# A change to a kernel

A Trainium2 kernel in Tile. Each change is traced through the code before it is run; then its result is given, and at the end why.

## The inputs

From the reference program:

~~~python
D_MODEL = 1024
BATCH = 1
SEQ = 2048
DEPTH = 1
N_META = 16
D_MIX = D_MODEL
GLA_HEADS = 4
GLA_DK = D_MIX // 4 // GLA_HEADS
GLA_DV = D_MIX // 2 // GLA_HEADS
GLA_RANK = 16
GLA_TAU = 16.0
GLA_CHUNK = 64
GLA_PAD = GLA_CHUNK - N_META
SWA_HEADS = 8
SWA_KV_HEADS = 2
SWA_GROUP = SWA_HEADS // SWA_KV_HEADS
SWA_HD = D_MIX // 2 // SWA_HEADS
SWA_WINDOW = 128
SWA_BLOCK = 128
ROPE_DIM = SWA_HD // 4
ROPE_THETA = 500000.0
D_FF = 4 * D_MODEL
EPS = 1e-5
IN_SIZES = (GLA_HEADS * GLA_DK,
            GLA_HEADS * GLA_DK,
            GLA_HEADS * GLA_DV,
            GLA_HEADS * GLA_DV,
            GLA_RANK,
            SWA_HEADS * SWA_HD,
            SWA_KV_HEADS * SWA_HD,
            SWA_KV_HEADS * SWA_HD)
D_IN = sum(IN_SIZES)
kernel_name = "hybrid_gla_swa_sink_meta_layer"
_drawn_inputs = setup_inputs
def setup_inputs(seed: int = 0) -> dict:
    key = jax.random.key(seed)
    ks = jax.random.split(key, 14)
    f32 = jnp.float32
    nrm = lambda k, shape, s: jax.random.normal(k, shape, f32) * s
    return {
        "x": nrm(ks[0], (BATCH, SEQ, D_MODEL), 1.0),
        "meta_tokens": nrm(ks[1], (N_META, D_MODEL), 1.0),
        "norm_mix_w": 1.0 + nrm(ks[2], (DEPTH, D_MODEL), 0.02),
        "w_in": nrm(ks[3], (DEPTH, D_MODEL, D_IN), D_MODEL ** -0.5),
        "w_gate_up": nrm(ks[4], (DEPTH, GLA_RANK, GLA_HEADS * GLA_DK), GLA_RANK ** -0.5),
        "b_gate": nrm(ks[5], (DEPTH, GLA_HEADS * GLA_DK), 0.1),
        "gla_norm_w": 1.0 + nrm(ks[6], (DEPTH, GLA_DV), 0.02),
        "sinks": nrm(ks[7], (DEPTH, SWA_HEADS), 1.0),
        "w_out": nrm(ks[8], (DEPTH, D_MIX, D_MODEL), D_MIX ** -0.5),
        "norm_ff_w": 1.0 + nrm(ks[9], (DEPTH, D_MODEL), 0.02),
        "w_ff1": nrm(ks[10], (DEPTH, D_MODEL, D_FF), D_MODEL ** -0.5),
        "w_ff2": nrm(ks[11], (DEPTH, D_FF, D_MODEL), D_FF ** -0.5),
        "final_norm_w": 1.0 + nrm(ks[12], (D_MODEL,), 0.02),
    }
def setup_inputs(seed=0):
    import zlib
    import numpy as np
    out = dict(_drawn_inputs(seed))
    spreads = {}
    factors = {'norm_mix_w': 3.112,
     'b_gate': 2.82,
     'gla_norm_w': 6.356,
     'sinks': 64.0,
     'norm_ff_w': 10.108,
     'final_norm_w': 8.265}
    for name, (base, spread) in spreads.items():
        noise = np.random.default_rng([zlib.crc32(name.encode()), seed]).standard_normal(out[name].shape)
        drawn = base * np.exp(spread * noise) if base else spread * noise
        out[name] = __import__('jax').numpy.asarray(drawn.astype(out[name].dtype))
    for name, factor in factors.items():
        out[name] = (out[name] * factor).astype(out[name].dtype)
    return out
~~~

## The kernel

This version passes the check below.

~~~python
import math
import numpy as np
import concourse.bass as bass
import concourse.tile as tile
from concourse import mybir
F32 = mybir.dt.float32
F32R = mybir.dt.float32r
U32 = mybir.dt.uint32
AF = mybir.ActivationFunctionType
ALU = mybir.AluOpType
PSUM = bass.MemoryType.PSUM
DRAM = bass.MemoryType.DRAM
P = 128
D = 1024
L = 2048
KT = 8
NM = 16
NB = 512
TB = L // NB
HALF = 1024
FF = 4096
EPS = 1e-5
VC = 656
VH = 328
LEVELS = (64, 32, 16, 8, 4, 2, 1)
F_SK, F_SQ, F_Q, F_K, F_R = 0, 1, 5, 7, 9
NFEAT = 13
class Layer:
    def __init__(self, tc, a, out):
        self.tc, self.nc, self.a, self.out = tc, tc.nc, a, out
    def consts(self, cp):
        nc, a = self.nc, self.a
        t = cp.tile([P, 35], F32, name="vecs", tag="vecs")
        nc.sync.dma_start(out=t, in_=a["vecs"])
        self.nmix, self.nff, self.nfin = t[:, 0:8], t[:, 8:16], t[:, 16:24]
        self.sinks, self.hsel, self.gn = t[:, 24:32], t[:, 32:34], t[:, 34:35]
        self.ones = cp.tile([P, P], F32, name="ones", tag="ones")
        nc.vector.memset(self.ones, 1.0)
        self.eps = cp.tile([P, 1], F32, name="eps", tag="eps")
        nc.vector.memset(self.eps, EPS)
        self.cp = cp
    def more_consts(self):
        nc, a, cp = self.nc, self.a, self.cp
        t = cp.tile([P, 576], F32, name="tabs", tag="tabs")
        nc.sync.dma_start(out=t, in_=a["tabs"])
        self.ident, self.smask = t[:, 0:P], t[:, P:544]
        self.csm = t[:, 544:576].rearrange("p (a n) -> p a n", a=2)
        self.lmask = cp.tile([P, len(LEVELS), 64], U32, name="lmask", tag="lmask")
        nc.sync.dma_start(out=self.lmask, in_=a["lmask"])
        self.wg = cp.tile([17, 256], F32, name="wg", tag="wg")
        nc.sync.dma_start(out=self.wg, in_=a["wg"])
        self.nsink = cp.tile([P, 8], F32, name="nsink", tag="nsink")
        nc.vector.tensor_scalar(self.nsink, self.sinks, -1.0, None, ALU.mult)
    def rsqrt(self, pool, src, n, scale, out, parts=P):
        nc = self.nc
        y = pool.tile([P, NB], F32, name="ny", tag="nt", bufs=2)[:parts, :n]
        t = pool.tile([P, NB], F32, name="nt", tag="nt", bufs=2)[:parts, :n]
        nc.scalar.activation(y, src, AF.Ln, bias=self.eps[:parts], scale=scale)
        nc.scalar.activation(y, y, AF.Exp, scale=-0.5)
        nc.vector.scalar_tensor_tensor(t, src, EPS / scale, y, ALU.add, ALU.mult)
        nc.vector.scalar_tensor_tensor(t, t, -0.5 * scale, y, ALU.mult, ALU.mult)
        nc.vector.scalar_tensor_tensor(out, t, 1.5, y, ALU.add, ALU.mult)
    def sumsq_add(self, src, acc, kt, n=NB, parts=P):
        nc = self.nc
        if kt == 0:
            nc.scalar.activation(acc, src, AF.Square)
        else:
            s = self.np_.tile([P, NB], F32, name="sq", tag="sq", bufs=2)[:parts, :n]
            nc.scalar.activation(s, src, AF.Square)
            nc.gpsimd.tensor_tensor(acc, acc, s, ALU.add)
    def rstd_bc(self, acc, n=NB):
        nc = self.nc
        ps = self.pd.tile([P, NB], F32, name="psn", tag="d")[:, :n]
        nc.tensor.matmul(ps, lhsT=self.ones, rhs=acc, start=True, stop=True)
        rb = self.np_.tile([P, NB], F32, name="rb", tag="rb", bufs=3)[:, :n]
        self.rsqrt(self.np_, ps, n, 1.0 / D, rb)
        return rb
    def rstd_tok(self, accs, n, out):
        nc = self.nc
        m = len(accs)
        ps = self.pd.tile([P, NB], F32, name="psn", tag="d")[:n, :m]
        for j, acc in enumerate(accs):
            nc.tensor.matmul(ps[:, j : j + 1], lhsT=acc, rhs=self.ones[:, :1], start=True, stop=True)
        self.rsqrt(self.np_, ps, m, 1.0 / D, out, parts=n)
    def split_w(self, src, n=1024, eng=None):
        nc, wp = self.nc, self.wp
        raw = wp.tile([P, 1024], F32, name="raw", tag="raw")[:, :n]
        nc.sync.dma_start(out=raw, in_=src)
        wh = wp.tile([P, 1024], F32R, name="wh", tag="wh")[:, :n]
        wl = wp.tile([P, 1024], F32R, name="wl", tag="wl")[:, :n]
        nc.scalar.activation(wh, raw, AF.Copy)
        (eng or nc.gpsimd).tensor_tensor(wl, raw, wh.bitcast(F32), ALU.subtract)
        return wh, wl
    def act(self, name, dt=F32R):
        return self.ap_.tile([P, NB], dt, name=name, tag="act")
    def split_scaled(self, src, w, hl):
        nc = self.nc
        h, l = hl
        nc.scalar.activation(h, src, AF.Copy, scale=w)
        nc.vector.scalar_tensor_tensor(l, src, w, h.bitcast(F32), ALU.mult, ALU.subtract)
    def mm3(self, ps, wh, wl, ah, al, first, last):
        nc = self.nc
        nc.tensor.matmul(ps, lhsT=wh, rhs=ah, start=first, stop=False)
        nc.tensor.matmul(ps, lhsT=wl, rhs=ah, start=False, stop=False)
        nc.tensor.matmul(ps, lhsT=wh, rhs=al, start=False, stop=last)
    def product(self, w, act, nk=KT, k0=0):
        wh, wl = w
        ps = self.pd.tile([P, NB], F32, name="psd", tag="d")
        for k in range(nk):
            c = slice((k0 + k) * P, (k0 + k + 1) * P)
            self.mm3(ps, wh[:, c], wl[:, c], *act(k), k == 0, k == nk - 1)
            if k % 4 == 3 and k != nk - 1:
                yield
        return ps
    def meta_prep(self, cp):
        nc = self.nc
        self.m_sk = cp.tile([P, NM], F32, name="m_sk", tag="m_sk")
        self.m_k = cp.tile([P, 2, NM], F32, name="m_k", tag="m_k")
        self.m_v = cp.tile([NM, VC], F32, name="m_v", tag="m_v")
        xm = cp.tile([P, KT, NM], F32, name="xm", tag="xm")
        nc.sync.dma_start(out=xm, in_=self.a["meta"])
        acc = cp.tile([P, NM], F32, name="macc", tag="macc")
        self.um = []
        for kt in range(KT):
            h = cp.tile([P, NM], F32R, name=f"umh{kt}", tag=f"umh{kt}")
            l = cp.tile([P, NM], F32R, name=f"uml{kt}", tag=f"uml{kt}")
            self.split_scaled(xm[:, kt, :], self.nmix[:, kt : kt + 1], (h, l))
            self.sumsq_add(xm[:, kt, :], acc, kt, NM)
            self.um.append((h, l))
        self.rbm = cp.tile([P, NM], F32, name="rbm", tag="rbm")
        nc.vector.tensor_copy(self.rbm, self.rstd_bc(acc, NM))
        self.rtm = cp.tile([NM, 1], F32, name="rtm", tag="rtm")
        self.rstd_tok([acc], NM, self.rtm)
    def rope(self, sp, raw, cs, n):
        nc = self.nc
        sw = sp.tile([P, NB], F32, name="sw", tag="sw", bufs=1)[:, :n]
        nc.vector.stream_shuffle(sw, raw, [(q + 8) % 16 if q < 16 else q for q in range(32)])
        nc.gpsimd.tensor_tensor(sw, sw, cs[:, 1, :], ALU.mult)
        nc.gpsimd.tensor_tensor(raw, raw, cs[:, 0, :], ALU.mult)
        nc.gpsimd.tensor_tensor(raw, raw, sw, ALU.add)
    def in_prep(self, blk):
        nc, a = self.nc, self.a
        acc = self.np_.tile([P, NB], F32, name="acc", tag="acc", bufs=2)
        row = []
        for kt in range(0, KT, 2):
            x = self.wp.tile([P, 1024], F32, name="x", tag="raw")
            nc.sync.dma_start(out=x, in_=a["x"][blk, :, kt : kt + 2, :].rearrange("p k c -> p (k c)"))
            for k in range(2):
                xk = x[:, k * NB : (k + 1) * NB]
                hl = self.act("uh"), self.act("ul")
                self.split_scaled(xk, self.nmix[:, kt + k : kt + k + 1], hl)
                self.sumsq_add(xk, acc, kt + k)
                row.append(hl)
        return row, acc
    def in_proj(self, hf, sp):
        nc, a = self.nc, self.a
        u, rb, accs, cs = [], [], [], []
        def prep(nb):
            row, acc = self.in_prep(2 * hf + nb)
            u.append(row)
            accs.append(acc)
        def weights(f, eng=None):
            return self.split_w(a["wf"][f].rearrange("p k c -> p (k c)"), eng=eng)
        def evac(f, nb, ps):
            st = sp.tile([P, NB], F32, name="st", tag="st", bufs=3)
            if F_Q <= f < F_K:
                nc.vector.scalar_tensor_tensor(st, ps, 0.125, rb[nb], ALU.mult, ALU.mult)
            else:
                nc.vector.tensor_tensor(st, ps, rb[nb], ALU.mult)
            if f < F_Q:
                self.rope(sp, st, cs[nb], NB)
            nc.sync.dma_start(out=self.feat[2 * hf + nb, :, f, :], in_=st)
        def meta_features(f, w):
            wh, wl = w
            ps = self.pd.tile([P, NB], F32, name="psd", tag="d")[:, :NM]
            for kt in range(KT):
                c = slice(kt * P, (kt + 1) * P)
                self.mm3(ps, wh[:, c], wl[:, c], *self.um[kt], kt == 0, kt == KT - 1)
            dst = self.m_sk if f == F_SK else self.m_k[:, f - F_K, :]
            nc.vector.tensor_tensor(dst, ps, self.rbm, ALU.mult)
            if f == F_SK:
                self.rope(sp, dst, self.csm, NM)
        def features(f):
            w = weights(f)
            for nb in range(2):
                ps = yield from self.product(w, lambda k: u[nb][k])
                evac(f, nb, ps)
                yield
            if hf == 0 and (f == F_SK or F_K <= f < F_R):
                meta_features(f, w)
                yield
        def values(ch):
            ws = []
            for k0, k1 in ((0, 3), (3, 6), (6, 8)):
                ws.append(self.split_w(a["wv"][ch, :, k0:k1, :].rearrange("p k c -> p (k c)"), (k1 - k0) * VH))
            def block(lhs, n):
                ps = self.pd.tile([P, NB], F32, name="psd", tag="d")[:n, :VH]
                for kt in range(KT):
                    ah, al = lhs(kt)
                    wh, wl = (t[:, (kt % 3) * VH : (kt % 3 + 1) * VH] for t in ws[kt // 3])
                    nc.tensor.matmul(ps, lhsT=ah, rhs=wh, start=kt == 0, stop=False)
                    nc.tensor.matmul(ps, lhsT=ah, rhs=wl, start=False, stop=False)
                    nc.tensor.matmul(ps, lhsT=al, rhs=wh, start=False, stop=kt == KT - 1)
                return ps
            if hf == 0:
                ps = block(lambda kt: self.um[kt], NM)
                nc.vector.tensor_scalar(self.m_v[:, ch * VH : (ch + 1) * VH], ps, self.rtm, None, ALU.mult)
            for j in range(8):
                c = slice((j % 4) * P, (j % 4 + 1) * P)
                ps = block(lambda kt: tuple(t[:, c] for t in u[j // 4][kt]), P)
                st = sp.tile([P, NB], F32, name="st", tag="st", bufs=3)[:, :VH]
                nc.scalar.activation(st, ps, AF.Copy, scale=rt[:, j : j + 1])
                nc.sync.dma_start(out=self.vals[8 * hf + j, :, ch * VH : (ch + 1) * VH], in_=st)
                if ch == 1:
                    self.have_v = 8 * hf + j + 1
                yield
        first = range(F_Q, F_Q + 3)
        ws = [weights(first[0], nc.vector)]
        prep(0)
        ws += [weights(f, nc.vector) for f in first[1:]]
        if hf == 0:
            self.more_consts()
        for i, f in enumerate(first):
            ps = yield from self.product(ws[i], lambda k: u[0][k])
            if i == 0:
                rb.append(self.rstd_bc(accs[0]))
            evac(f, 0, ps)
            yield
            if i == 0:
                prep(1)
                rb.append(self.rstd_bc(accs[1]))
                rt = sp.tile([P, 8], F32, name="rt", tag="rt", bufs=2)
                self.rstd_tok([accs[j // 4][:, (j % 4) * P : (j % 4 + 1) * P] for j in range(8)], P, rt)
                if hf == 0:
                    self.meta_prep(sp)
                for nb in range(2):
                    t = sp.tile([P, 2, NB], F32, name="cs", tag="cs", bufs=2)
                    nc.sync.dma_start(out=t, in_=a["cs"][2 * hf + nb])
                    cs.append(t)
        for i, f in enumerate(first):
            ps = yield from self.product(ws[i], lambda k: u[1][k])
            evac(f, 1, ps)
            if hf == 0 and f >= F_K:
                meta_features(f, ws[i])
            yield
        yield from features(F_K + 1)
        yield from values(0)
        yield from values(1)
        for f in range(F_SK, F_Q):
            yield from features(f)
        self.have_s = 8 * hf + 8
        for f in range(F_R, NFEAT):
            yield from features(f)
        self.have_r = 8 * hf + 8
    def swa_setup(self, cp):
        nc = self.nc
        self.kr = cp.tile([P, 4, 272], F32R, name="kr", tag="kr")
        self.vm = cp.tile([64, 2, P], F32R, name="vm", tag="vm")
        self.ptm = cp.tile([64, NB], F32R, name="ptm", tag="ptm")
        for c in range(4):
            nc.vector.tensor_scalar(self.ptm[:, c * P : (c + 1) * P], self.ones[:64], 0.0, None, ALU.mult)
        for c in range(2):
            nc.vector.tensor_scalar(self.vm[:, c, :], self.ones[:64], 0.0, None, ALU.mult)
    def swa_meta(self):
        self.split_keys(self.m_sk, slice(P, P + NM))
        for r in (0, 32):
            self.split_vals(self.m_v[:, 528:656], self.vm[r : r + NM], shift=r)
    def split_keys(self, src, cols):
        nc, kr = self.nc, self.kr
        lo, up = slice(0, 64), slice(64, P)
        a, b = src[lo], src[up]
        nc.scalar.activation(kr[lo, 0, cols], a, AF.Copy)
        nc.scalar.activation(kr[up, 2, cols], b, AF.Copy)
        nc.scalar.activation(kr[up, 1, cols], a, AF.Copy)
        nc.scalar.activation(kr[lo, 3, cols], b, AF.Copy)
        h0 = kr[lo, 0, cols].bitcast(F32)
        h1 = kr[up, 2, cols].bitcast(F32)
        nc.vector.tensor_tensor(kr[lo, 1, cols], a, h0, ALU.subtract)
        nc.vector.tensor_tensor(kr[up, 3, cols], b, h1, ALU.subtract)
        nc.vector.tensor_tensor(kr[up, 0, cols], a, h0, ALU.subtract)
        nc.vector.tensor_tensor(kr[lo, 2, cols], b, h1, ALU.subtract)
    def split_vals(self, src, dst, shift=0):
        nc = self.nc
        s = src.rearrange("p (a b) -> p a b", a=2)
        nc.scalar.activation(dst[:, :, 0:64], s, AF.Copy)
        if shift:
            hi = self.vm[0:NM, :, 0:64].bitcast(F32)
        else:
            hi = dst[:, :, 0:64].bitcast(F32)
        nc.vector.tensor_tensor(dst[:, :, 64:128], s, hi, ALU.subtract)
    def swa_load(self, b, sp):
        nc = self.nc
        blk, j = b // 4, b % 4
        ft = sp.tile([P, 5, P], F32, name="ft", tag="ft")
        nc.sync.dma_start(out=ft, in_=self.feat[blk, :, F_SK:F_Q, j * P : (j + 1) * P])
        vr = sp.tile([P, P], F32, name="vr", tag="vr")
        nc.sync.dma_start(out=vr, in_=self.vals[b, :, 528:656])
        return ft, vr
    def swa(self, sp):
        while not (self.have_s and self.have_v):
            yield
        self.swa_meta()
        ld = self.swa_load(0, sp)
        prev = None
        nblk = L // P
        for b in range(nblk):
            yield
            ft, vr = ld
            nc = self.nc
            cur = 0 if b % 2 else P + NM
            prv = P + NM - cur
            self.split_keys(ft[:, 0, :], slice(cur, cur + P))
            vc = sp.tile([P, 2, P], F32R, name="vc", tag="vc", bufs=2)
            self.split_vals(vr, vc)
            qs = sp.tile([P, 8, P], F32R, name="qs", tag="qs")
            lo, up = slice(0, 64), slice(64, P)
            q = ft[:, 1:5, :]
            nc.scalar.activation(qs[lo, 0:4, :], q[lo], AF.Copy)
            nc.scalar.activation(qs[up, 4:8, :], q[up], AF.Copy)
            nc.vector.tensor_tensor(qs[up, 0:4, :], q[lo], qs[lo, 0:4, :].bitcast(F32), ALU.subtract)
            nc.vector.tensor_tensor(qs[lo, 4:8, :], q[up], qs[up, 4:8, :].bitcast(F32), ALU.subtract)
            yield
            yield
            win = slice(P, 272) if b == 0 else slice(0, 272)
            off = P + NM if b % 2 == 0 else 0
            mask = self.smask[:, off + win.start : off + win.stop]
            oT = sp.tile([P, 4, P], F32, name="oT", tag="oT")
            parts = [(cur, vc)] if b == 0 else [(prv, prev), (cur, vc)]
            pk = []
            for kv in range(2):
                pk.append((yield from self.swa_scores(kv, sp, qs, win, mask)))
            if b + 1 < nblk:
                while self.have_s <= b + 1:
                    yield
                ld = self.swa_load(b + 1, sp)
            for kv in range(2):
                yield from self.swa_values(kv, sp, pk[kv], parts, oT)
            nc.sync.dma_start(out=self.mix[b // 4, :, 4:8, (b % 4) * P : (b % 4 + 1) * P], in_=oT)
            self.done_s = b + 1
            prev = vc
    def swa_scores(self, kv, sp, qs, win, mask):
        nc = self.nc
        w = win.stop - win.start
        p = sp.tile([P, 4, 272], F32, name="p", tag="p", bufs=2)
        st = sp.tile([P, 6, 4], F32, name="sst", tag="sst", bufs=2)
        m, nm, es, sm, rs = (st[:, i, :] for i in range(5))
        for g in range(4):
            ps = self.pm.tile([P, NB], F32, name="sc", tag="sx", bufs=2)[:, :w]
            qh = qs[:, 4 * kv + g, :]
            nc.tensor.matmul(ps, lhsT=qh, rhs=self.kr[:, 2 * kv, win], start=True, stop=False)
            nc.tensor.matmul(ps, lhsT=qh, rhs=self.kr[:, 2 * kv + 1, win], start=False, stop=True)
            nc.vector.tensor_tensor_reduce(p[:, g, win], ps, mask, 0.125, -1e30, ALU.add, ALU.max, m[:, g : g + 1])
            if g % 2:
                yield
        hs = slice(4 * kv, 4 * kv + 4)
        nc.vector.scalar_tensor_tensor(nm, m, -1.0, self.nsink[:, hs], ALU.mult, ALU.min)
        nc.vector.tensor_tensor(es, self.sinks[:, hs], nm, ALU.add)
        nc.scalar.activation(es, es, AF.Exp)
        for g in range(4):
            nc.scalar.activation(
                p[:, g, win], p[:, g, win], AF.Exp, bias=nm[:, g : g + 1], accum_out=sm[:, g : g + 1]
            )
        nc.vector.tensor_tensor(rs, sm, es, ALU.add)
        nc.vector.reciprocal(rs, rs)
        for g in range(4):
            nc.vector.tensor_scalar(p[:, g, win], p[:, g, win], rs[:, g : g + 1], None, ALU.mult)
        return p
    def swa_values(self, kv, sp, p, parts, oT):
        nc = self.nc
        pt = self.pm.tile([P, NB], F32, name="trm", tag="sx", bufs=2)
        for g in range(4):
            nc.tensor.transpose(pt[:NM, g * P : (g + 1) * P], p[:, g, P : P + NM], self.ident)
        nc.scalar.activation(self.ptm[0:NM, :], pt[:NM], AF.Copy)
        nc.vector.tensor_tensor(self.ptm[32 : 32 + NM, :], pt[:NM], self.ptm[0:NM, :].bitcast(F32), ALU.subtract)
        pv = None
        last = 2 * len(parts)
        jobs = [(self.vm[:48, kv, :], [self.ptm[:48, :]])]
        n = 0
        for c0, vv in parts:
            pt = self.pm.tile([P, NB], F32, name="tr", tag="sx", bufs=2)
            for g in range(4):
                nc.tensor.transpose(pt[:, g * P : (g + 1) * P], p[:, g, c0 : c0 + P], self.ident)
            ph = sp.tile([P, NB], F32R, name="ph", tag="ph")
            pl = sp.tile([P, NB], F32R, name="pl", tag="pl")
            nc.scalar.activation(ph, pt, AF.Copy)
            nc.vector.tensor_tensor(pl, pt, ph.bitcast(F32), ALU.subtract)
            jobs.append((vv[:, kv, :], [ph, pl]))
            yield
            if pv is None:
                pv = self.pm.tile([P, NB], F32, name="pv", tag="pv", bufs=1)
            for lhs, rhs in jobs:
                for r in rhs:
                    nc.tensor.matmul(pv, lhsT=lhs, rhs=r, start=n == 0, stop=n == last)
                    n += 1
            jobs = []
        ol = sp.tile([64, NB], F32, name="ol", tag="pl")
        nc.scalar.activation(ol, pv[64:P, :], AF.Copy)
        nc.vector.tensor_tensor(
            oT[64 * kv : 64 * kv + 64].rearrange("p a b -> p (a b)"), pv[0:64, :], ol, ALU.add
        )
        yield
    def log_sigmoid(self, z, out):
        nc = self.nc
        nc.scalar.activation(out, z, AF.Abs)
        nc.scalar.activation(out, out, AF.Exp, scale=-1.0)
        nc.scalar.activation(out, out, AF.Ln, bias=1.0)
        nc.vector.scalar_tensor_tensor(out, z, 0.0, out, ALU.min, ALU.subtract)
    def gla_setup(self, cp):
        nc = self.nc
        self.S = cp.tile([P, 2, 2, P], F32, name="S", tag="S")
        nc.gpsimd.memset(self.S, 0.0)
        self.qpad = cp.tile([P, 2, 2, P], F32, name="qpad", tag="qpad")
        nc.gpsimd.memset(self.qpad, 0.0)
        self.lrT = cp.tile([17, P], F32, name="lrT", tag="lrT")
        nc.vector.memset(self.lrT, 1.0)
    def gpsum(self, name):
        return self.pm.tile([P, NB], F32, name=name, tag="gl", bufs=2)
    def gates(self, gp, lr, n):
        nc = self.nc
        ps = self.gpsum("lr")
        nc.tensor.transpose(ps[:16, :n], lr, self.ident[:n, :n])
        nc.vector.tensor_copy(self.lrT[0:16, :n], ps[:16, :n])
        yield
        ps = self.gpsum("z")
        for hp in range(2):
            nc.tensor.matmul(
                ps[:, hp * n : (hp + 1) * n], lhsT=self.wg[:, hp * P : (hp + 1) * P], rhs=self.lrT[:, :n],
                start=True, stop=True,
            )
        B = gp.tile([P, 2 * P], F32, name="B", tag="B")[:, : 2 * n]
        g = gp.tile([P, 2 * P], F32, name="g", tag="g", bufs=1)[:, : 2 * n]
        self.log_sigmoid(ps[:, : 2 * n], g)
        for c in (slice(0, n), slice(n, 2 * n)):
            nc.vector.tensor_tensor_scan(B[:, c], self.ones[:, :n], g[:, c], 0.0, ALU.mult, ALU.add)
        return B.rearrange("p (a n) -> p a n", a=2)
    def decayed_keys(self, gp, B, k, n):
        nc = self.nc
        kt = gp.tile([P, 2, P], F32, name="kt", tag="kl", bufs=2)[:, :, :n]
        nc.gpsimd.tensor_tensor(kt, B[:, :, n - 1 : n].to_broadcast([P, 2, n]), B, ALU.subtract)
        nc.scalar.activation(kt, kt, AF.Exp, scale=1.0 / 16.0)
        nc.vector.tensor_tensor(kt, kt, k, ALU.mult)
        return kt
    def transpose_keys(self, gp, kt, n):
        nc = self.nc
        ps = self.gpsum("kT")
        for hp in range(2):
            nc.tensor.transpose(ps[:n, hp * P : (hp + 1) * P], kt[:, hp, :], self.ident)
        kT = gp.tile([P, 2 * P], F32, name="kT", tag="kT")[:n]
        nc.scalar.activation(kT, ps[:n, : 2 * P], AF.Copy)
        return kT
    def outer(self, kT, v, n):
        nc = self.nc
        ps = self.gpsum("kv")
        for hp in range(2):
            nc.tensor.matmul(
                ps[:, hp * 256 : (hp + 1) * 256], lhsT=kT[:, hp * P : (hp + 1) * P],
                rhs=v[:n, hp * 256 : (hp + 1) * 256], start=True, stop=True,
            )
        return ps
    def gla_load(self, b, gp):
        nc = self.nc
        qk = gp.tile([P, 4, P], F32, name="qk", tag="qk", bufs=2)
        nc.sync.dma_start(out=qk, in_=self.feat[b // 4, :, F_Q:F_R, (b % 4) * P : (b % 4 + 1) * P])
        v = gp.tile([P, 528], F32, name="v", tag="v", bufs=2)
        nc.sync.dma_start(out=v, in_=self.vals[b, :, 0:528])
        return qk, v
    def gla(self, gp):
        nc = self.nc
        while self.have_v < 1:
            yield
        ld = self.gla_load(0, gp)
        B = yield from self.gates(gp, self.m_v[:, 512:528], NM)
        kt = self.decayed_keys(gp, B, self.m_k, NM)
        yield
        kT = self.transpose_keys(gp, kt, NM)
        yield
        ps = self.outer(kT, self.m_v, NM)
        for hp in range(2):
            for h in range(2):
                r = slice(64 * h, 64 * h + 64)
                c = hp * 256 + h * P
                nc.vector.tensor_copy(self.S[r, hp, h, :], ps[r, c : c + P])
        nblk = L // P
        for b in range(nblk):
            qk, v = ld
            if b + 1 < nblk:
                while self.have_v <= b + 1:
                    yield
                ld = self.gla_load(b + 1, gp)
            yield from self.gla_chunk(b, gp, qk, v)
            self.done_g = b + 1
    def gla_level(self, li, gp, B, k):
        nc = self.nc
        s = LEVELS[li]
        nb = 64 // s
        def view(t):
            return t.rearrange("p a (n two s) -> p (a n) two s", two=2, s=s)
        Bv = view(B)
        c = Bv[:, :, 0, s - 1 : s].to_broadcast([P, 2 * nb, s])
        E = gp.tile([P, 2, P], F32, name="E", tag="E", bufs=2)
        Ev = view(E)
        nc.gpsimd.tensor_tensor(Ev[:, :, 0, :], c, Bv[:, :, 0, :], ALU.subtract)
        nc.gpsimd.tensor_tensor(Ev[:, :, 1, :], Bv[:, :, 1, :], c, ALU.subtract)
        nc.scalar.activation(E, E, AF.Exp, scale=1.0 / 16.0)
        kl = gp.tile([P, 2, P], F32, name="kl", tag="kl", bufs=2)
        nc.gpsimd.tensor_tensor(kl, k, E, ALU.mult)
        ql = gp.tile([P, 2, 2, 64], F32, name="ql", tag="ql", bufs=2)
        qv = self.qpad.rearrange("p h a (n two s) -> p h (a n) two s", two=2, s=s)
        er = Ev[:, :, 1, :].unsqueeze(1).to_broadcast([P, 2, 2 * nb, s])
        nc.vector.tensor_tensor(
            ql.rearrange("p h a (n s) -> p h (a n) s", s=s), qv[:, :, :, 1, :], er, ALU.mult
        )
        return kl, ql
    def gla_level_mm(self, li, AT, kl, ql):
        nc = self.nc
        s = LEVELS[li]
        ps = self.gpsum("lv")
        for hp in range(2):
            nc.tensor.matmul(
                ps[:, hp * P : (hp + 1) * P], lhsT=kl[:, hp, :], rhs=ql[:, :, hp, :], start=True, stop=True
            )
        av = AT.rearrange("p h (n two s) -> p h n two s", two=2, s=s)
        mk = self.lmask[:, li, :].rearrange("p (n s) -> p n s", s=s)
        nc.vector.copy_predicated(
            av[:, :, :, 1, :], mk.unsqueeze(1).to_broadcast([P, 4, 64 // s, s]),
            ps[:, :256].rearrange("p (h n s) -> p h n s", h=4, s=s),
        )
    def gla_chunk(self, b, gp, qk, v):
        nc = self.nc
        cols = slice((b % 4) * P, (b % 4 + 1) * P)
        q, k = qk[:, 0:2, :], qk[:, 2:4, :]
        B = yield from self.gates(gp, v[:, 512:528], P)
        nc.gpsimd.tensor_copy(self.qpad[0:64, 0], q[0:64])
        nc.gpsimd.tensor_copy(self.qpad[64:P, 1], q[64:P])
        qkp = gp.tile([P, 2, P], F32, name="qkp", tag="E", bufs=2)
        nc.gpsimd.tensor_tensor(qkp, q, k, ALU.mult)
        yield
        ps = self.gpsum("dg")
        for hp in range(2):
            nc.tensor.matmul(ps[:, 2 * hp : 2 * hp + 2], lhsT=qkp[:, hp, :], rhs=self.hsel, start=True, stop=True)
        dg = gp.tile([P, 4], F32, name="dg", tag="dg")
        nc.vector.tensor_copy(dg, ps[:, 0:4])
        AT = gp.tile([P, 4, P], F32, name="AT", tag="AT", bufs=1)
        for h in range(4):
            nc.gpsimd.tensor_scalar(AT[:, h, :], self.ident, dg[:, h : h + 1], 1.0, ALU.mult, ALU.mult)
        yield
        lv = [self.gla_level(0, gp, B, k)]
        yield
        for li in range(len(LEVELS)):
            if li + 1 < len(LEVELS):
                lv.append(self.gla_level(li + 1, gp, B, k))
            yield
            self.gla_level_mm(li, AT, *lv[li])
        eB = gp.tile([P, 2, P], F32, name="eB", tag="eB", bufs=1)
        nc.scalar.activation(eB, B, AF.Exp, scale=1.0 / 16.0)
        qB = gp.tile([P, 2, P], F32, name="qB", tag="qB", bufs=1)
        nc.gpsimd.tensor_tensor(qB, q, eB, ALU.mult)
        kt = self.decayed_keys(gp, B, k, P)
        yield
        kT = self.transpose_keys(gp, kt, P)
        yield
        po = self.gpsum("o")
        for h in range(4):
            c = slice(h * P, (h + 1) * P)
            nc.tensor.matmul(po[:, c], lhsT=AT[:, h, :], rhs=v[:, c], start=True, stop=False)
            nc.tensor.matmul(po[:, c], lhsT=qB[:, h // 2, :], rhs=self.S[:, h // 2, h % 2, :], start=False, stop=True)
        o = gp.tile([P, 4, P], F32, name="o", tag="o", bufs=1)
        st = gp.tile([P, 2, 4], F32, name="gst", tag="gst")
        for h in range(4):
            nc.scalar.activation(o[:, h, :], po[:, h * P : (h + 1) * P], AF.Square, accum_out=st[:, 0, h : h + 1])
        t4 = gp.tile([P, 3, 4], F32, name="t4", tag="t4")
        vv, y, t = (t4[:, i, :] for i in range(3))
        nc.vector.tensor_scalar(vv, st[:, 0, :], 1.0 / P, EPS, ALU.mult, ALU.add)
        nc.scalar.activation(y, vv, AF.Ln)
        nc.scalar.activation(y, y, AF.Exp, scale=-0.5)
        nc.vector.tensor_tensor(t, y, y, ALU.mult)
        nc.vector.scalar_tensor_tensor(t, t, -0.5, vv, ALU.mult, ALU.mult)
        nc.vector.scalar_tensor_tensor(st[:, 1, :], t, 1.5, y, ALU.add, ALU.mult)
        nc.vector.tensor_tensor(
            o, po.rearrange("p (h c) -> p h c", h=4), st[:, 1, :].unsqueeze(2).to_broadcast([P, 4, P]), ALU.mult
        )
        yield
        ps = self.outer(kT, v, P)
        for hp in range(2):
            for h in range(2):
                rr = slice(64 * h, 64 * h + 64)
                c = hp * 256 + h * P
                nc.vector.scalar_tensor_tensor(
                    self.S[rr, hp, h, :], self.S[rr, hp, h, :], eB[rr, hp, P - 1 : P], ps[rr, c : c + P],
                    ALU.mult, ALU.add,
                )
        while self.have_r <= b:
            yield
        r = gp.tile([P, 4, P], F32, name="r", tag="r")
        nc.sync.dma_start(out=r, in_=self.feat[b // 4, :, F_R:NFEAT, cols])
        rf = r.rearrange("p a b -> p (a b)")
        sg = gp.tile([P, NB], F32, name="sg", tag="sg", bufs=1)
        self.log_sigmoid(rf, sg)
        nc.scalar.activation(sg, sg, AF.Exp)
        nc.gpsimd.tensor_tensor(sg, sg, rf, ALU.mult)
        yield
        pt = self.gpsum("oT")
        for h in range(4):
            nc.tensor.transpose(pt[:, h * P : (h + 1) * P], o[:, h, :], self.ident)
        mo = gp.tile([P, 4, P], F32, name="mo", tag="o", bufs=1)
        nc.vector.scalar_tensor_tensor(mo.rearrange("p a b -> p (a b)"), pt, self.gn, sg, ALU.mult, ALU.mult)
        nc.sync.dma_start(out=self.mix[b // 4, :, 0:4, cols], in_=mo)
    def trunk(self, blks, halloc, hid_pool):
        nc, a = self.nc, self.a
        nbs = range(len(blks))
        mx = []
        for nb in nbs:
            row = []
            for kt in range(0, KT, 2):
                t = self.wp.tile([P, 1024], F32, name="mx", tag="raw")
                nc.sync.dma_start(out=t, in_=self.mix[blks[nb], :, kt : kt + 2, :].rearrange("p k c -> p (k c)"))
                for k in range(2):
                    h, l = self.act("mh"), self.act("ml")
                    tk = t[:, k * NB : (k + 1) * NB]
                    nc.scalar.activation(h, tk, AF.Copy)
                    nc.vector.tensor_tensor(l, tk, h.bitcast(F32), ALU.subtract)
                    row.append((h, l))
            mx.append(row)
        hs = [[None] * KT for _ in nbs]
        accs = [self.np_.tile([P, NB], F32, name="acc", tag="acc", bufs=2) for _ in nbs]
        for m in range(KT):
            w = self.split_w(a["wo"][m].rearrange("p k c -> p (k c)"))
            for nb in nbs:
                h = halloc()
                nc.sync.dma_start(out=h, in_=a["x"][blks[nb], :, m, :])
                ps = yield from self.product(w, lambda k: mx[nb][k])
                nc.vector.tensor_tensor(h, h, ps, ALU.add)
                self.sumsq_add(h, accs[nb], m)
                hs[nb][m] = h
                yield
        f = [[None] * KT for _ in nbs]
        for nb in nbs:
            for m in range(KT):
                hl = self.act("fh"), self.act("fl")
                self.split_scaled(hs[nb][m], self.nff[:, m : m + 1], hl)
                f[nb][m] = hl
        rb = [self.rstd_bc(accs[nb]) for nb in nbs]
        for g in range(8):
            hid = []
            for t in range(4):
                w = self.split_w(a["w1"][4 * g + t].rearrange("p k c -> p (k c)"))
                row = []
                for nb in nbs:
                    ps = yield from self.product(w, lambda k: f[nb][k])
                    r = self.np_.tile([P, NB], F32, name="fr", tag="sq", bufs=2)
                    nc.vector.scalar_tensor_tensor(r, ps, 0.0, rb[nb], ALU.max, ALU.mult)
                    nc.scalar.activation(r, r, AF.Square)
                    h = hid_pool.tile([P, NB], F32R, name="hh", tag="hid")
                    l = hid_pool.tile([P, NB], F32R, name="hl", tag="hid")
                    nc.scalar.activation(h, r, AF.Copy)
                    nc.vector.tensor_tensor(l, r, h.bitcast(F32), ALU.subtract)
                    row.append((h, l))
                    yield
                hid.append(row)
            if g == 7:
                accs = [self.np_.tile([P, NB], F32, name="acc", tag="acc", bufs=2) for _ in nbs]
            for mp in range(4):
                w = self.split_w(a["w2"][g, mp].rearrange("p m k c -> p (m k c)"))
                for mi in range(2):
                    m = 2 * mp + mi
                    for nb in nbs:
                        ps = yield from self.product(w, lambda k: hid[k][nb], 4, 4 * mi)
                        h = hs[nb][m]
                        nc.vector.tensor_tensor(h, h, ps, ALU.add)
                        if g == 7:
                            self.sumsq_add(h, accs[nb], m)
                        yield
        for nb in nbs:
            rf = self.rstd_bc(accs[nb])
            for m in range(KT):
                h = hs[nb][m]
                nc.vector.scalar_tensor_tensor(h, h, self.nfin[:, m : m + 1], rf, ALU.mult, ALU.mult)
                nc.sync.dma_start(out=self.out[blks[nb], :, m, :], in_=h)
    def drive(self, dense):
        for _ in dense:
            self.mix_stage()
    def mix_stage(self):
        for s in list(self.streams):
            if next(s, self) is self:
                self.streams.remove(s)
    def need_mix(self, n):
        while min(self.done_s, self.done_g) < n:
            self.mix_stage()
    def run(self):
        tc, nc = self.tc, self.nc
        nc.scalar.preload_act_table_set("natural_log_exp_and_others")
        self.have_v = self.have_s = self.have_r = 0
        self.done_s = self.done_g = 0
        with (
            tc.tile_pool(name="scratch", bufs=1, space=DRAM) as dr,
            tc.tile_pool(name="const", bufs=1) as cp,
            tc.tile_pool(name="norm", bufs=1) as self.np_,
            tc.tile_pool(name="wts", bufs=3) as self.wp,
            tc.tile_pool(name="acts", bufs=32) as self.ap_,
            tc.tile_pool(name="pd", bufs=3, space=PSUM) as self.pd,
            tc.tile_pool(name="pm", bufs=1, space=PSUM) as self.pm,
        ):
            self.feat = dr.tile([TB, P, NFEAT, NB], F32, name="feat", tag="feat")
            self.vals = dr.tile([L // P, P, VC], F32, name="vals", tag="vals")
            self.mix = dr.tile([TB, P, KT, NB], F32, name="mix", tag="mix")
            self.consts(cp)
            with (
                tc.tile_pool(name="mixc", bufs=1) as mc,
                tc.tile_pool(name="swa", bufs=1) as sp,
                tc.tile_pool(name="gla", bufs=1) as gp,
            ):
                self.swa_setup(mc)
                self.gla_setup(mc)
                self.streams = [self.gla(gp), self.swa(sp)]
                with tc.tile_pool(name="sa", bufs=1) as sa:
                    self.drive(self.in_proj(0, sa))
                    self.drive(self.in_proj(1, sa))
                with tc.tile_pool(name="hidB", bufs=8) as hb:
                    for blk in range(2):
                        self.need_mix(4 * blk + 4)
                        self.drive(self.trunk([blk], lambda: self.act("h", F32), hb))
                    self.need_mix(16)
            with tc.tile_pool(name="hC", bufs=16) as hc, tc.tile_pool(name="hidC", bufs=16) as hb:
                self.drive(self.trunk([2, 3], lambda: hc.tile([P, NB], F32, name="h", tag="h"), hb))
def rope_tables(pos):
    inv = (1.0 / (np.float32(500000.0) ** (np.arange(0, 16, 2, dtype=np.float32) / np.float32(16)))).astype(np.float32)
    ang = (pos.astype(np.float32)[None, :] * inv[:, None]).astype(np.float32)
    c = np.ones((64, pos.size), np.float32)
    s = np.zeros((64, pos.size), np.float32)
    c[0:8] = c[8:16] = np.cos(ang)
    s[0:8] = -np.sin(ang)
    s[8:16] = np.sin(ang)
    return np.stack([np.tile(c, (2, 1)), np.tile(s, (2, 1))], axis=1)
def layout(inp):
    f = {k: np.asarray(v) for k, v in inp.items()}
    A = {}
    A["x"] = f["x"][0].T.reshape(KT, P, TB, NB).transpose(2, 1, 0, 3)
    A["meta"] = f["meta_tokens"].T.reshape(KT, P, NM).transpose(1, 0, 2)
    vecs = [f[n].reshape(KT, P).T for n in ("norm_mix_w", "norm_ff_w", "final_norm_w")]
    w = f["w_in"][0]
    sq = [np.concatenate([np.arange(64) + 1552 + 64 * t, np.arange(64) + 1552 + 64 * (4 + t)]) for t in range(4)]
    cols = [np.arange(2064, 2192)] + sq + [np.arange(P) + c for c in (0, 128, 256, 384, 1024, 1152, 1280, 1408)]
    A["wf"] = np.stack([w[:, c].reshape(KT, P, P).transpose(1, 0, 2) for c in cols])
    vc = np.concatenate([np.arange(512, 1024), np.arange(1536, 1552), np.arange(2192, 2320)])
    A["wv"] = w[:, vc].reshape(KT, P, 2, VH).transpose(2, 1, 0, 3)
    rows = np.concatenate([np.arange(512)] + [c - 1552 + 512 for c in sq])
    A["wo"] = f["w_out"][0][rows].reshape(KT, P, KT, P).transpose(2, 1, 0, 3)
    A["w1"] = f["w_ff1"][0].reshape(KT, P, 32, P).transpose(2, 1, 0, 3)
    A["w2"] = f["w_ff2"][0].reshape(8, 4, P, 4, 2, P).transpose(0, 3, 2, 4, 1, 5)
    A["wg"] = np.concatenate([f["w_gate_up"][0], f["b_gate"]], axis=0)
    pos = np.arange(L) + NM
    A["cs"] = rope_tables(pos).reshape(P, 2, TB, NB).transpose(2, 0, 1, 3)
    i, j = np.arange(P)[:, None], np.arange(P)[None, :]
    neg = np.float32(-1e30)
    pv = np.where(j > i, np.float32(0), neg)
    cu = np.where(j <= i, np.float32(0), neg)
    mt = np.zeros((P, NM), np.float32)
    tabs = [np.eye(P, dtype=np.float32), cu, mt, pv, mt, cu, rope_tables(np.arange(NM)).reshape(P, 2 * NM)]
    A["tabs"] = np.concatenate(tabs, axis=1)
    lm = np.zeros((P, len(LEVELS), 64), np.uint32)
    jj = np.arange(P)
    for n, s in enumerate(LEVELS):
        for c in range(64):
            blk = c // s
            lm[:, n, c] = (jj // (2 * s) == blk) & (jj % (2 * s) < s)
    A["lmask"] = lm
    hs = np.zeros((P, 2), np.float32)
    hs[:64, 0] = 1
    hs[64:, 1] = 1
    A["vecs"] = np.concatenate(vecs + [np.broadcast_to(f["sinks"][0], (P, 8)), hs, f["gla_norm_w"][0][:, None]], axis=1)
    return {k: np.ascontiguousarray(v) for k, v in A.items()}
def kernel(**inputs):
    import concourse.bacc as bacc
    from concourse.bass_utils import run_bass_kernel_spmd
    A = layout(inputs)
    nc = bacc.Bacc("TRN2", target_bir_lowering=False, num_devices=1)
    aps = {k: nc.dram_tensor(k, v.shape, mybir.dt.from_np(v.dtype), kind="ExternalInput").ap() for k, v in A.items()}
    out = nc.dram_tensor("out", (TB, P, KT, NB), F32, kind="ExternalOutput").ap()
    with tile.TileContext(nc) as tc:
        Layer(tc, aps, out).run()
    res = run_bass_kernel_spmd(nc, [A], core_ids=[0]).results[0]["out"]
    return np.ascontiguousarray(
        np.asarray(res).transpose(0, 3, 2, 1).reshape(1, L, D)
    )
~~~

## The check

Each version is built for the chip and then run in the instruction-level simulator with its race detector on. The run must end, and the outputs must be finite and agree with the reference within bounds. A version can fail by a data race, a semaphore race, a deadlock, NaN or inf, wrong values, a read of memory that it has not written, or a refusal by the build. The simulator fills memory that was never written with NaN and refuses most reads of bytes that still belong to an earlier tile. Tile gives a tile its slot at its first write; tiles of one tag take their slots in the order in which the code first writes them, while other ready work may be reordered; a deadlock over slots is found when the kernel is built. The race detector takes semaphore waits and drains, with what follows from them, as order. Queue order serves between TensorE's matmuls and transposes, except in the row-tile case below; on another engine it does not order a compute instruction's write after an earlier compute instruction's read, whatever the distance. It also counts as data races, when nothing orders them, two engines on one PSUM bank and 32-partition quadrant, reads included; two matmuls from different row tiles of one tiling mode into one bank and quadrant; and two Pool instructions in which different Q7 cores both read or both write the same 16 partitions, the cores being counted from each operand's start partition. A wait on an engine's compute instruction covers its earlier compute instructions. Most reads of SBUF or PSUM bytes last written under another tensor's name are refused, padding included.

## Change 1, to the kernel above

~~~diff
--- before.py
+++ after.py
@@ -220,23 +220,23 @@
         ws += [weights(f, nc.vector) for f in first[1:]]
         if hf == 0:
             self.more_consts()
+        pss = []
         for i, f in enumerate(first):
-            ps = yield from self.product(ws[i], lambda k: u[0][k])
-            if i == 0:
-                rb.append(self.rstd_bc(accs[0]))
-            evac(f, 0, ps)
-            yield
-            if i == 0:
-                prep(1)
-                rb.append(self.rstd_bc(accs[1]))
-                rt = sp.tile([P, 8], F32, name="rt", tag="rt", bufs=2)
-                self.rstd_tok([accs[j // 4][:, (j % 4) * P : (j % 4 + 1) * P] for j in range(8)], P, rt)
-                if hf == 0:
-                    self.meta_prep(sp)
-                for nb in range(2):
-                    t = sp.tile([P, 2, NB], F32, name="cs", tag="cs", bufs=2)
-                    nc.sync.dma_start(out=t, in_=a["cs"][2 * hf + nb])
-                    cs.append(t)
+            pss.append((yield from self.product(ws[i], lambda k: u[0][k])))
+        rb.append(self.rstd_bc(accs[0]))
+        for i, f in enumerate(first):
+            evac(f, 0, pss[i])
+            yield
+        prep(1)
+        rb.append(self.rstd_bc(accs[1]))
+        rt = sp.tile([P, 8], F32, name="rt", tag="rt", bufs=2)
+        self.rstd_tok([accs[j // 4][:, (j % 4) * P : (j % 4 + 1) * P] for j in range(8)], P, rt)
+        if hf == 0:
+            self.meta_prep(sp)
+        for nb in range(2):
+            t = sp.tile([P, 2, NB], F32, name="cs", tag="cs", bufs=2)
+            nc.sync.dma_start(out=t, in_=a["cs"][2 * hf + nb])
+            cs.append(t)
         for i, f in enumerate(first):
             ps = yield from self.product(ws[i], lambda k: u[1][k])
             evac(f, 1, ps)
~~~

### Trace

1. The diff has one hunk, inside `in_proj`, run for `hf` 0 and 1.
 - Added `pss = []`: a Python list of PSUM tiles of pool `pd`, tag `"d"`.
 - The first loop over `first = range(5, 8)` now only appends the three results of `product` on block 0.
 - `rb.append(self.rstd_bc(accs[0]))` moves from after the first product to after the third. It touches `pd` tag `"d"`, `np_` tags `"nt"` and `"rb"`.
 - A second loop runs `evac(f, 0, pss[i])` with a `yield` each. It touches `sp` tag `"st"` and DRAM `feat`.
 - `prep(1)`, the second `rstd_bc`, `rt`, `rstd_tok`, `meta_prep` and the `cs` loads move from after the first evacuation to after the third. They touch tags `"raw"`, `"act"`, `"acc"`, `"rt"`, `"cs"` and `"d"`.

2. Names and indices. `pss[i]` is filled for i = 0, 1, 2 and read for the same i. `(yield from ...)` in parentheses inside `append` is legal Python and returns the `ps` that `product` returns. The lambda `lambda k: u[0][k]` is consumed inside the call, and `u[0]` exists after `prep(0)`. `rb[0]` is appended before the first `evac(f, 0, ...)`, and `rb[1]` before any `evac(f, 1, ps)`. In `evac`, f is 5, 6 or 7, so `if f < F_Q` is false and `cs[nb]` is not touched while `cs` is empty. Python-level order is complete.

3. SBUF tags around the move. `ws` holds three weight pairs: `wh` has 3 slots and `wl` has 3, from `bufs=3` of `wts`. All three pairs are written before the loop, and no further `split_w` runs until `features(F_K + 1)`, after all six products. `"raw"` in `prep(1)` takes slots whose readers are splits and squares that depend only on loaded data and on `"act"` slots. `"act"` has 32 slots: `prep(0)` uses 16, `prep(1)` the other 16. For `hf` = 1, the slots of `hf` = 0 free when its last products have run. `"acc"` has 2 slots, one per prep. None of these counts grows.

4. PSUM budget. `pd` declares `bufs=3` and every tile in it has tag `"d"`, shape [P, NB] F32, 512 × 4 = 2048 bytes, one bank: 3 banks. `pm` has `sx` 2, `pv` 1 and `gl` 2: 5 banks. The sum is 8, all that the chip has per partition. The `"d"` tag therefore has exactly three slots.

5. Run the new first loop for `hf` = 0, listing first writes of tag `"d"`. Nothing before it in `run` uses the tag: `consts`, `swa_setup` and `gla_setup` allocate no `pd` tile, and `prep(0)` writes only SBUF.
 - i = 0, f = 5: `ps = self.pd.tile(..., name="psd", tag="d")`, first written by `mm3` with `start=first` at k = 0. It takes slot 0. 24 matmuls follow (8 k-tiles times 3).
 - i = 1, f = 6: slot 1, 24 matmuls.
 - i = 2, f = 7: slot 2, 24 matmuls.
 These products need only `ws` and `u[0]`, so all three can complete.
 In between, the yields inside `product` (at k = 3) call `mix_stage`. `gla` waits on `self.have_v < 1` and `swa` on `have_s and have_v`; both counters are 0, so neither issues anything, and neither uses `pd` in any case.

6. Then `rstd_bc(accs[0])` allocates `ps = self.pd.tile([P, NB], F32, name="psn", tag="d")` and its first write is `nc.tensor.matmul(ps, lhsT=self.ones, rhs=acc, start=True, stop=True)`. That is the fourth first write of tag `"d"`. Question: which slot can it get? It needs one of the slots 0, 1, 2 to be released, and a tile is released only after all of its accessors.
 - `pss[0]` has as its last accessor `nc.vector.scalar_tensor_tensor(st, ps, 0.125, rb[nb], ALU.mult, ALU.mult)` in `evac(5, 0, pss[0])`.
 - `pss[1]` has the same line for f = 6.
 - `pss[2]` has `nc.vector.tensor_tensor(st, ps, rb[nb], ALU.mult)` for f = 7.
 No other instruction reads any of the three.

7. Each of those readers also reads `rb[0]`. `rb[0]` is the tile written by `self.rsqrt(self.np_, ps, n, 1.0 / D, rb)`, whose first instruction is `nc.scalar.activation(y, src, AF.Ln, ...)` with `src` the `psn` tile, and whose last is `nc.vector.scalar_tensor_tensor(out, t, 1.5, y, ...)`. So:
 - the `psn` matmul waits for a release among `pss[0..2]`;
 - each release waits for its evacuation;
 - each evacuation waits for `rb[0]`;
 - `rb[0]` waits for the `psn` matmul.
 The cycle is closed.

8. Could reordering open it? Suppose the scheduler places the `psn` matmul ahead of the third product, since `acc` may be ready early. Tiles of one tag are first written in the order of the code, so `psn` comes after `pss[2]` and cannot take slot 2 first. All three earlier tiles must hold slots before it. Could the `psn` view be smaller and share a bank? It is the full [:, :512], and slots are one bank each. No escape appears.

9. Compare the removed form to see what dependency it kept. There, after one product the order of first writes was `psd`(5), `psn`, then, once evacuated, the rest: `psn` took slot 1 with slot 0 still held, and both could drain. At most two tiles were mutually waiting against three slots. The change raises this to four against three.

10. Remaining places, briefly. `rstd_tok` and `meta_prep` also take tag `"d"`, one tile at a time, each drained by `rsqrt` or a copy that depends on nothing held; had the earlier point been passable, they would flow. `"st"` with `bufs=3` holds three evacuations, each drained by its DMA to `feat`. The later loop on block 1 is unchanged, and its `evac` uses the already computed `rb[1]`. `have_v`, `have_s` and `have_r` are set further down, so the streams read `feat` and `vals` no earlier than before. The values would be the same arithmetic on the same operands.

11. Weighing: the only fault found is the slot cycle of step 7. It occurs on the first pass of `hf` = 0 and needs no particular timing. No race or wrong value can be met before it, as slot allocation is done while the kernel is scheduled. The forecast is that the build reports a deadlock over the slots of tag `"d"` in pool `pd`.

Verdict before the run: it deadlocks (chance of passing: 2 in 100).

### Result

The version deadlocked.

~~~text
DeadlockException: Deadlock detected!
Tile cs_2646 (needed by I-2647, InstDMACopy from kernel.py::238) is waiting for a slot of tag 'cs' (without tag= or offset=, a tile's tag is its name) of pool 'sa' (bufs=2); all of that tag's slots are held by cs_467, cs_469.
Tile psn_276 (needed by I-277, InstMatmult from kernel.py::74) is waiting for a slot of tag 'd' of pool 'pd' (bufs=3); all of that tag's slots are held by psd_201, psd_226, psd_251.
Tile wh_583 (needed by I-585, InstActivation from kernel.py::91) is waiting for a slot of tag 'wh' (without tag= or offset=, a tile's tag is its name) of pool 'wts' (bufs=3); all of that tag's slots are held by wh_114, wh_183, wh_189.
Tile raw_681 (needed by I-682, InstDMACopy from kernel.py::88) is waiting for a slot of tag 'raw' (without tag= or offset=, a tile's tag is its name) of pool 'wts' (bufs=3); all of that tag's slots are held by raw_581, raw_669, raw_675.
If the tiles on a line above must be live at the same time, raise bufs= for their tag or give some of them another tag.
  line 779, in kernel: with tile.TileContext(nc) as tc:
~~~

## Trying a fix

Step 7 found it: `psn_276`, needed by the matmul I-277, is the fourth `"d"` tile against `bufs=3`, and `psd_201`, `psd_226` and `psd_251` are the three entries of `pss`. The `rstd_bc(accs[0])` line must come before the third product.

~~~diff
--- before.py
+++ after.py
@@ -221,8 +221,8 @@
         if hf == 0:
             self.more_consts()
+        rb.append(self.rstd_bc(accs[0]))
         pss = []
         for i, f in enumerate(first):
             pss.append((yield from self.product(ws[i], lambda k: u[0][k])))
-        rb.append(self.rstd_bc(accs[0]))
         for i, f in enumerate(first):
             evac(f, 0, pss[i])
~~~

`psn` is now written first and needs only `accs[0]`; `rsqrt` drains it into `rb[0]`, so its slot serves one of the three products. All three can then finish and be evacuated. Three held tiles fill the three slots exactly, but nothing they wait for needs a fourth. The `cs`, `wh` and `raw` waits look like followers of the same cycle; a hidden second fault is the small remaining risk. Chance of passing: 94 in 100.

The patched version passed the check.

The run confirms that asking for `psn` ahead of the three products opens the cycle and hides no second fault; the patched version was not run on a chip. The patch cures the fault for the check and keeps the batched evacuations, but the third product now waits for `rsqrt` to drain `psn`. "needs only `accs[0]`" is false: the matmul also reads `self.ones`. "must come before" holds only while `psn` shares the three slots of tag "d".

## Why change 1 failed

The rule that decides is that a slot is released only after all accessors of its tile, while tiles of one tag take their slots in the order of the code. The order comes from the check's account of Tile; the release is the rule that step 6 states, and the message shows all three slots held. Before the change, `rstd_bc(accs[0])` followed the first product, so only two tiles of the tag had to be held at once, and `evac` could free the first without a fourth slot.

On a chip. The build stops while the instructions are being ordered, so no program exists and nothing reaches a chip.

The trace in hindsight. The real cause was reached. Steps 5 to 7 decide it, and step 8 rightly used the order of first writes to rule out an early `psn`.

Step 3 is inexact in saying that the readers of "raw" slots "depend only on loaded data and on `"act"` slots": the last two holders before `prep(1)` come from `split_w`, whose readers write "wh" and "wl" slots, and squares write "acc" or "sq". For the first half this changes nothing, as three pairs fit three slots. Step 10 is inexact in saying that the tag "d" tiles of `rstd_tok` and the `rstd_bc` call in `meta_prep` are drained by `rsqrt` "or a copy": only `rsqrt` reads those, and the `tensor_copy` in `meta_prep` reads the SBUF tile `rb`. Step 9 is inexact in "once evacuated, the rest": with slots 0 and 1 held the third slot was still free, so the next tile of tag "d" did not have to wait for an evacuation. None of this touches the verdict.

The result settles the doubt in step 8, whether the scheduler might escape.

To carry over. When a change collects several PSUM results before draining them, count the live tiles of that tag, including any tile that a helper such as `rstd_bc` takes from it to compute a value the draining itself reads.
